# A change to a kernel

A Trainium2 kernel in raw Bass. Each change is traced through the code before it is run; then its result is given, and at the end why.

## The inputs

From the reference program:

~~~python
D_MODEL = 1024
BATCH = 1
SEQ = 256
DEPTH = 4
CHUNK = 64
N_MIXERS = 3
HEAD_DIM = 64
N_HEADS = D_MODEL // HEAD_DIM
D_FF = -(-8 * D_MODEL // (3 * 256)) * 256
RMS_EPS = 1e-6
ROPE_THETA = 10000.0
RW_DECAY_LORA = max(32, int(round(1.8 * D_MODEL ** 0.5 / 32)) * 32)
RW_AAA_LORA = max(32, int(round(1.8 * D_MODEL ** 0.5 / 32)) * 32)
RW_MV_LORA = max(32, int(round(1.3 * D_MODEL ** 0.5 / 32)) * 32)
RW_GATE_LORA = max(32, int(round(0.6 * D_MODEL ** 0.8 / 32)) * 32)
RW_GN_EPS = HEAD_DIM * 1e-5
SB_QBLOCK = 128
DS_TOPK_MAX = 256
DS_IDX_HEADS = 8
DS_IDX_DIM = 64
DS_QBLOCK = CHUNK
DS_IN_WIDTH = 3 * D_MODEL + DS_IDX_HEADS * DS_IDX_DIM + DS_IDX_DIM + DS_IDX_HEADS
N_RWKV = (DEPTH + 2) // 3
N_SB = (DEPTH + 1) // 3
N_DSA = DEPTH // 3
DEPTH_2 = 2
N_HEADS_A = 8
N_HEADS_B = 8
D_A = N_HEADS_A * HEAD_DIM
D_B = N_HEADS_B * HEAD_DIM
D_MIX = D_A + D_B
D_IN = 4 * D_A + 4 * D_B
DILATED_PATTERNS = ((128, 1), (512, 4), (2048, 16))
MOBA_BLOCK = 256
def setup_inputs(seed=0):
    out = dict(first_inputs(seed))
    for name, value in second_inputs(seed + 1).items():
        if name != "x":
            out[name + "_2"] = value
    return out
def setup_inputs(seed=0):
    import zlib
    import numpy as np
    out = dict(_drawn_inputs(seed))
    spreads = {}
    factors = {'norm_mix': 2.905,
     'norm_ffn': 3.805,
     'rw_w1': 8.0,
     'rw_w2': 8.0,
     'rw_a0': 3.064,
     'rw_v0': 8.0,
     'rw_v1': 3.494,
     'rw_v2': 3.455,
     'rw_k_k': 5.496,
     'rw_k_a': 3.096,
     'rw_ln_w': 7.155,
     'rw_ln_b': 6.515,
     'ds_q_norm': 8.0,
     'ds_k_norm': 8.0,
     'pre_norm_gain_2': 3.163,
     'post_norm_gain_2': 19.067,
     'b_ada_2': 3.278}
    for name, (base, spread) in spreads.items():
        noise = np.random.default_rng([zlib.crc32(name.encode()), seed]).standard_normal(out[name].shape)
        drawn = base * np.exp(spread * noise) if base else spread * noise
        out[name] = jnp.asarray(drawn.astype(out[name].dtype))
    for name, factor in factors.items():
        out[name] = (out[name] * factor).astype(out[name].dtype)
    return out
~~~

## The kernel

This version passes the check below. Parts that the changes do not touch are left out, as marked.

~~~python
from contextlib import ExitStack
import numpy as np
import concourse.bass as bass
from concourse import mybir
ALU = mybir.AluOpType
ACT = mybir.ActivationFunctionType
F32 = mybir.dt.float32
F32R = mybir.dt.float32r
I32 = mybir.dt.int32
AX_X = mybir.AxisListType.X
P = 128
D = 1024
S = 256
KD = D // P
# ... lines 15 to 25 left out
def const_table():
# ... lines 27 to 53 left out
    for o in i:
# ... lines 55 to 57 left out
        elif d < 2 * r:
# ... lines 59 to 81 left out
    off, at = {}, 0
# ... lines 83 to 100 left out
    def at(self, name, key):
        return self.sems[name], 1 if self.rehearsal else self.value[name, key]
# ... lines 103 to 105 left out
def build(nc, A, out_ap, OFF, NCONST):
    ctx = ExitStack()
    with ctx:
        def sb(name, shape, dt=F32):
            return ctx.enter_context(nc.sbuf_tensor(name, shape, dt))
        def sem(name):
            return ctx.enter_context(nc.semaphore(name))
# ... lines 113 to 118 left out
        BUF = {}
# ... lines 120 to 135 left out
        rope_keep = sb("rope_keep", [P, 2, S])
        PS2 = [ctx.enter_context(nc.psum_tensor(f"ps{i}", [P, 2, 512], F32)) for i in range(4)]
        PSB = [PS2[i // 2][:, i % 2, :] for i in range(8)]
        book = Book({n: sem(f"s_{n}") for n in ("unit", "mm", "hi", "act", "lo", "dve", "pool")})
        up, at, mark = book.up, book.at, book.mark
        s_raw = [sem(f"s_raw{i}") for i in range(RAW)]
        s_ada = [sem(f"s_ada{i}") for i in range(4)]
        s_tab, s_const, s_rest, s_x, s_pos, s_out = (sem(f"s_{n}") for n in ("tab", "const", "rest", "x", "pos", "out"))
        s_rows = [sem(f"s_rows{i}") for i in range(3)]
        s_down, s_down_g, s_tail, s_lora_up, s_v2 = (sem(f"s_{n}") for n in ("down", "down_g", "tail", "lora_up", "v2"))
        def C(name, a=0, b=None):
            o, n = OFF[name]
            return CT[:, o + a:o + (n if b is None else b)]
# ... lines 149 to 182 left out
        def whole(kn, n):
            return lambda r: r[:, 0:kn * n].rearrange("p (k n) -> p k n", k=kn)
        plan, first_piece = [], {}
        def plan_w(w, c0, count, kt=KD):
            v = wview(w)
            for g in range(count):
                for k0 in range(0, kt, 8):
                    kn = min(8, kt - k0)
                    c = c0 + g * 256
                    plan.append((True, kn, [(whole(kn, 256), v[:, k0:k0 + kn, c:c + 256])]))
# ... lines 193 to 283 left out
        def barrier(e, me, name, others=("mm", "unit", "act", "dve", "pool")):
            mark(me, name)
            if me == "mm":
                mark("unit", name)
            for o in others:
                if o != me and not (me == "mm" and o == "unit"):
                    e.wait_ge(*at(o, name))
        def next_units(kt):
            k = 0
            while k < kt:
                u = cur["unit"]
                cur["unit"] += 1
# ... lines 296 to 300 left out
        def fm_unit(e, key, o, kt, k0, kn, u, src, ready):
            e.wait_ge(book.sems["lo"], u + 1)
# ... lines 303 to 314 left out
            i.then_inc(*up("unit", *([key] if k0 + kn == kt else [])))
# ... lines 316 to 319 left out
        def wide_block(e, key, kt, src, ready, *free):
            o = bank_pair(e, key, *free)
            for k0, kn, u in next_units(kt):
                e.wait_ge(book.sems["lo"], u + 1)
# ... lines 324 to 333 left out
                i.then_inc(*up("unit", *([key] if k0 + kn == kt else [])))
        def tm_block(e, key, src, ready, *free):
            o = bank(e, key, *free)
            for k0, kn, u in next_units(KD):
                e.wait_ge(book.sems["lo"], u + 1)
# ... lines 339 to 350 left out
                i.then_inc(*up("unit", *([key] if k0 + kn == KD else [])))
# ... lines 352 to 356 left out
        def hi(e, count=2):
            for u in range(cur["hi"], min(cur["hi"] + count, len(units))):
                j, k0, kn = units[u]
                e.wait_ge(s_raw[j % RAW], landed[j])
                if u >= UNITS:
                    e.wait_ge(book.sems["unit"], u - UNITS + 1)
                e.activation(wh[:, u % UNITS, 0:kn * 256], raw[:, j % RAW, k0 * 256:(k0 + kn) * 256], ACT.Copy).then_inc(*up("hi"))
                cur["hi"] = u + 1
        def lo(e, count=2):
            for u in range(cur["lo"], min(cur["lo"] + count, len(units))):
                j, k0, kn = units[u]
                e.wait_ge(book.sems["hi"], u + 1)
                e.wait_ge(s_raw[j % RAW], landed[j])
                if u >= UNITS:
                    e.wait_ge(book.sems["unit"], u - UNITS + 1)
                e.tensor_tensor(wl[:, u % UNITS, 0:kn * 256], raw[:, j % RAW, k0 * 256:(k0 + kn) * 256],
                                wh[:, u % UNITS, 0:kn * 256].bitcast(F32), ALU.subtract).then_inc(*up("lo"))
                cur["lo"] = u + 1
# ... lines 375 to 384 left out
        for nm, n in (("norm_mix", 32), ("norm_ffn", 32), ("rw_w0", 16), ("rw_a0", 16), ("rw_k_k", 16), ("rw_k_a", 16)):
# ... lines 386 to 411 left out
        SQ = FM(8)
        ysq = BUF[3][:, 0:1024].rearrange("p (k t) -> p k t", k=KD)
# ... lines 414 to 420 stand in the diff
            e.dma_start(whole(KD, 256)(ada_slot[i]), w).then_inc(s_ada[i % 4], 16)
        down, down_mixed = (BUF[i][:, :].rearrange("p (k n) -> p k n", k=KD) for i in (9, 10))
        tail = BUF[12][:, 1024:2048].rearrange("p (k n) -> p k n", k=KD)
        lora_up, v2_up = BUF[6][:, 1024:2048], v2_rows[32:64, :]
        def load_down(e, n):
            for name, a, z, landed_ in (("rw_w1", 0, 64, s_down), ("rw_a1", 64, 128, s_down), ("rw_g1", 128, 256, s_down_g)):
# ... lines 427 to 437 left out
        def sync_program(e):
# ... lines 439 to 442 left out
            tables = {first_piece["sb"] + 3: ("sb", BUF[12][:, 0:256], "sbb", 256),
                      first_piece["ds"] + 3: ("ds", BUF[9][:, 0:512], "cos1", 512),
                      first_piece["hy", 0] + 3: (("hy", 0), BUF[9][:, 0:768], "dil", 768),
                      first_piece["hy", 1] + 3: (("hy", 1), BUF[9][:, 0:768], "dil", 768)}
            sb0, ffn1 = first_piece["sb"], first_piece["ffn", 1]
            ada_at = {sb0 + 4: (0, 1, 2), sb0 + 10: (3, 4), sb0 + 13: (5, 6), sb0 + 15: (7, 8), sb0 + 16: (9, 10, 11),
                      ffn1 + 5: (12, 13, 14), ffn1 + 12: (15,)}
            def ada_after(i):
                if i < 3:
# ... lines 452 to 461 stand in the diff
                    load_up(e, 0)
                    load_tail(e, 0)
# ... lines 464 to 468 left out
                if j == first_piece["ffn", 0] + RAW + 3:
                    for engine in ("mm", "unit", "act", "dve", "pool"):
                        e.wait_ge(*at(engine, ("ffn", 0)))
                    e.dma_start(pos_i, A["positions_2"].to_broadcast([P, S])).then_inc(s_pos, 16)
                if j == first_piece["ffn", 2] + RAW + 3:
                    for engine in ("mm", "unit", "act", "dve", "pool"):
# ... lines 475 to 480 left out
                if j in tables:
                    stage, dst, name, width = tables[j]
                    for engine in ("mm", "unit", "act", "dve", "pool"):
# ... lines 484 to 489 left out
                if j in ada_at:
                    for i in ada_at[j]:
                        for ev in ada_after(i):
# ... lines 493 to 501 stand in the diff
                    if plan[j - RAW][0]:
                        e.wait_ge(book.sems["lo"], last_unit[j - RAW] + 1)
# ... lines 504 to 559 left out
        def pe_ffn(e, layer):
            h = both(H_)
            mark("mm", ("ffn", layer))
            mark("unit", ("ffn", layer))
            for i in range(11):
# ... lines 565 to 569 left out
                if layer == 1 and i in (4, 8):
                    pe_ada(e, 5 + i // 4)
                if layer == 1 and i in (6, 10):
                    pe_mod(e, 5 + i // 4)
# ... lines 574 to 577 left out
        def pe_ada(e, t):
            o = bank(e, ("ada", t), ("act", ("ada", t)))
            if t == 0:
                e.wait_ge(*at("dve", "scb"))
            blocks = [2 * t, 2 * t + 1]
            for i in blocks:
                e.wait_ge(s_ada[i % 4], 16 * (i // 4 + 1))
            for k in range(KD):
                for c in range(4):
                    w = whole(KD, 256)(ada_slot[blocks[c // 2]])
                    q = e.matmul(o[32 * c:32 * c + 32, 0:128], scb[:, k, :], w[:, k, c % 2 * P:c % 2 * P + P],
                                 start=k == 0, stop=k == KD - 1, skip_group_check=True)
            q.then_inc(*up("mm", ("ada block", 2 * t), ("ada block", 2 * t + 1), ("ada", t)))
        def pe_mod(e, t):
            o = bank(e, ("mod", t), ("dve", ("mod", t)))
            e.wait_ge(*at("act", ("ada", t)))
            e.matmul(o[:, 0:4], ada_rows[:, 0:P], C("sel"), start=True, stop=True,
                     skip_group_check=True).then_inc(*up("mm", ("mod", t)))
# ... lines 596 to 601 left out
        def pe_rwkv(e, layer, n):
# ... lines 603 to 732 left out
            for g in range(4):
                first_products(LEVELS[g])
                values = block_halves(2, 0, g)
                next(values)
# ... lines 737 to 739 left out
                next(values)
# ... lines 741 to 795 left out
                    product(o, j, par, Tt, tile_of(Lk, j, par), True).then_inc(*up("mm", ("u", n, 2 * j, par)))
# ... lines 797 to 902 left out
        def pe_stickbreak(e, layer):
            mark("mm", ("sb", 0))
            mark("unit", ("sb", 0))
            mark("mm", ("tables", "sb"))
            mark("unit", ("tables", "sb"))
            cur["first"] = 4
            q_, k_, V = FM(1), FM(4), TM(5)
            h = parts_of(HH, HL)
            sp_, at_ = sb_pairs(BUF[0]), sb_pairs(BUF[8])
            def block(name, g):
                ready = [[("dve", ("xl", "f", layer - 1, k // 2))] for k in range(KD)] if (name, g) == ("q", 0) else None
                if name == "v":
                    tm_block(e, ("sb", "v", g), h, None, ("dve", ("sb", "v", g)))
# ... lines 916 to 923 left out
            def scores(g):
# ... lines 925 to 927 left out
                for r in range(2):
                    p_ = 2 * g + r
                    for a in range(2):
                        e.matmul(os[r][:, a, 0:256], k_[half(a), p_, 0:128], q_[half(a), p_, :], start=True, stop=False, skip_group_check=True)
                    for a in range(2):
                        e.matmul(os[r][:, a, 256:384], k_[half(a), p_, 128:256], q_[half(a), p_, 128:256], start=False, stop=False, skip_group_check=True)
# ... lines 934 to 938 left out
            def sums(g):
                for r in range(2):
                    p_ = 2 * g + r
                    o = PS2[r]
                    e.wait_ge(*at("dve", ("sb", "sp", p_)))
                    for a in range(2):
                        e.matmul(o[:, a, 0:384], C("ntri"), sp_[r][:, a, :], start=False, stop=False, skip_group_check=True)
                    for a in range(2):
                        i = e.matmul(o[:, a, 128:256], C("nones"), sp_[r][:, a, 256:384], start=False, stop=True, skip_group_check=True)
                    i.then_inc(*up("mm", ("sb", "w", p_)))
            def values(g):
                e.wait_ge(*at("dve", ("sb", "v", g)))
                for r in range(2):
                    p_ = 2 * g + r
                    o = bank(e, ("sb", "o", p_), ("dve", ("sb", "o", p_)))
                    e.wait_ge(*at("act", ("sb", "at", p_)))
                    for a in range(2):
                        hd = (2 * p_ + a) * HD
                        e.matmul(o[half(a), 0:256], V[:, 0, hd:hd + HD], at_[r][:, a, 0:256], start=True, stop=False, skip_group_check=True)
                    for a in range(2):
                        hd = (2 * p_ + a) * HD
                        i = e.matmul(o[half(a), 128:256], V[:, 1, hd:hd + HD], at_[r][:, a, 256:384], start=False, stop=True, skip_group_check=True)
                    i.then_inc(*up("mm", ("sb", "o", p_)))
# ... lines 962 to 966 left out
            scores(0)
            block("q", 1)
            block("k", 1)
            sums(0)
            block("v", 1)
            values(0)
            scores(1)
            pe_ada(e, 0)
            block("q", 2)
            block("k", 2)
            sums(1)
            pe_mod(e, 0)
            block("v", 2)
            values(1)
            scores(2)
            pe_ada(e, 1)
            block("q", 3)
            block("k", 3)
# ... lines 985 to 1004 stand in the diff
            def scores(hh):
                rows_, p_ = slice(64 * (hh % 2), 64 * (hh % 2) + 64), hh // 2
                o = bank(e, (L, "qk", hh), ("dve", (L, "lg", hh)))
                e.matmul(o[:, 0:128], q_[rows_, p_, 0:128], k_[rows_, p_, 0:128], start=True, stop=True, skip_group_check=True)
                e.matmul(o[:, 128:384], q_[rows_, p_, 128:256], k_[rows_, p_, :], start=True, stop=True,
                         skip_group_check=True).then_inc(*up("mm", (L, "qk", hh)))
# ... lines 1011 to 1016 left out
            def values(p_):
                o = bank(e, (L, "pv", p_), ("act", (L, "pv", p_)))
                for hh in (2 * p_, 2 * p_ + 1):
                    rows_ = slice(64 * (hh % 2), 64 * (hh % 2) + 64)
                    e.wait_ge(*at("act", (L, "pT", hh)))
                    e.matmul(o[rows_, 0:256], V[:, 0, hh * HD:hh * HD + HD], pT[hh % 5][:, 0:256], start=True, stop=False, skip_group_check=True)
                    i = e.matmul(o[rows_, 128:256], V[:, 1, hh * HD:hh * HD + HD], pT[hh % 5][:, 256:384], start=False, stop=True, skip_group_check=True)
                i.then_inc(*up("mm", (L, "pv", p_)))
            for i in range(16 + 5):
                if i >= 5 and (i - 5) % 2:
                    values((i - 5) // 2)
                if i < 16:
                    scores(i)
# ... lines 1030 to 1039 stand in the diff
                e.wait_ge(*at(*ev))
            e.matmul(o[:, 0:m * S], C(rot), xs, start=True, stop=True, skip_group_check=True).then_inc(*up("mm", key))
        def pe_dsa(e, layer):
            barrier(e, "mm", ("ds", 0))
            hf, q_, k_, V = FM(0), FM(1), FM(4), TM(5)
# ... lines 1045 to 1048 left out
            mark("unit", ("tables", "ds"))
# ... lines 1050 to 1068 left out
            def norm(name, sq):
# ... lines 1070 to 1074 left out
            def rope(name, dst, g):
                pe_rope(e, ("ds", "rope " + name, g), dst[:, 2 * g:2 * g + 2, :], "rot1", 2, ("dve", ("ds", "norm " + name, g)))
# ... lines 1077 to 1086 left out
            block("k", 0)
            norm("q", FM(11))
            for i in range(1, 4):
# ... lines 1090 to 1107 stand in the diff
            pr = [BUF[7][:, s_ * 768:s_ * 768 + 768].rearrange("p (u x) -> p u x", u=2) for s_ in range(2)]
            pT = [BUF[8][:, s_ * 768:s_ * 768 + 768].rearrange("p (u x) -> p u x", u=2) for s_ in range(2)]
            if layer == 0:
# ... lines 1111 to 1114 left out
            mark("unit", ("tables", L))
            h = parts_of(HH, HL)
            def block(name, g, engine="dve"):
                first = (name, g) == ("q", 0)
                (tm_block if name == "v" else fm_block_8)(e, (L, name, g), h, [[("dve", (L, "hl", k))] for k in range(KD)] if first else None,
# ... lines 1120 to 1122 left out
            def rope(name, g, slot):
                o = bank(e, (L, "rope " + name, g), ("dve", (L, "rope " + name, g)))
                e.wait_ge(*at("dve", (L, "sin " + name, g)))
                e.matmul(o[:, :], C("rot2"), FM(12)[:, 2 * slot:2 * slot + 2, :], start=True, stop=True,
                         skip_group_check=True).then_inc(*up("mm", (L, "rope " + name, g)))
            def scores(p):
                os = [bank(e, (L, "qk", p, u), ("dve", (L, "lg", p, u))) for u in range(2)]
                for name in ("q", "k"):
                    e.wait_ge(*at("dve", (L, "rope " + name, p // 2)))
                for u in range(2):
                    e.matmul(os[u][:, 0:128], q_[half(u), p, 0:128], k_[half(u), p, 0:128], start=True, stop=True, skip_group_check=True)
                for u in range(2):
                    e.matmul(os[u][:, 128:384], q_[half(u), p, 128:256], k_[half(u), p, :], start=True, stop=True,
                             skip_group_check=True).then_inc(*up("mm", (L, "qk", p, u)))
# ... lines 1137 to 1143 left out
            def values(p):
                o = bank(e, (L, "pv", p), ("act", (L, "pv", p)))
                e.wait_ge(*at("act", (L, "v", p // 2)))
                e.wait_ge(*at("act", (L, "pT", p, 1)))
                for u in range(2):
                    hd = (2 * p + u) * HD
                    e.matmul(o[half(u), 0:256], V[:, 0, hd:hd + HD], pT[p % 2][:, u, 0:256], start=True, stop=False, skip_group_check=True)
                for u in range(2):
                    hd = (2 * p + u) * HD
                    i = e.matmul(o[half(u), 128:256], V[:, 1, hd:hd + HD], pT[p % 2][:, u, 256:384], start=False, stop=True, skip_group_check=True)
                i.then_inc(*up("mm", (L, "pv", p)))
# ... lines 1155 to 1160 left out
            scores(0)
            block("k", 1)
            rope("q", 1, 2)
            scores(1)
# ... lines 1165 to 1168 left out
            values(0)
            block("q", 2)
            scores(2)
            values(1)
            block("k", 2)
            rope("q", 2, 0)
            scores(3)
# ... lines 1176 to 1179 left out
            values(2)
            block("q", 3)
            scores(4)
            values(3)
            block("k", 3)
            rope("q", 3, 2)
            scores(5)
# ... lines 1187 to 1190 left out
            values(4)
            block("G", 0, "act")
            scores(6)
            values(5)
            block("G", 1, "act")
            scores(7)
# ... lines 1197 to 1199 left out
            values(6)
            block("G", 3, "act")
            values(7)
# ... lines 1203 to 1238 left out
        def act_add_x(e, tag, layer, gain):
            log_and_exp(e)
            key = "o" if tag == "o" else "d"
            for g in range(4):
                count = 6 if tag == "f" else 2
                hi(e, count if g < 3 else count - 2)
                if tag == "f" and g < 3:
                    e.wait_ge(*at("unit", ("d", layer, g)))
                    e.wait_ge(*(at("dve", ("d", layer, g - 2)) if g > 1 else at("dve", ("ac", layer, 9 + g))))
                    e.activation(two(BUF[6][:, (g % 2) * 512:(g % 2) * 512 + 512]), twin(("d", layer, g))[1], ACT.Copy).then_inc(*up("act", ("d rest", layer, g)))
# ... lines 1249 to 1274 left out
        def act_ada(e, t):
            e.wait_ge(*at("mm", ("ada", t)))
            if t:
                e.wait_ge(*at("mm", ("mod", t - 1)))
            e.activation(ada_rows, PS("ada", t)[:, 0:P], ACT.Copy).then_inc(*up("act", ("ada", t)))
        def act_ffn(e, layer):
# ... lines 1281 to 1283 left out
            def rest(key, i, dst):
                e.wait_ge(*at("unit", (key, layer, i)))
                e.activation(two(dst), twin((key, layer, i))[1], ACT.Copy).then_inc(*up("act", (key + " rest", layer, i)))
            def rounded(i):
                act_split(e, act_[i % 2], hs(2 * i, 2)[0], ("ac", layer, i), ("hh", layer, i))
            for i in range(11):
# ... lines 1290 to 1292 left out
                else:
                    rounded(i - 1)
# ... lines 1295 to 1298 left out
                rest("g", i, sil[i % 2])
                e.wait_ge(*at("dve", ("sl", layer, i)))
                e.activation(sil[i % 2], sil[i % 2], ACT.Silu).then_inc(*up("act", ("silu", layer, i)))
                if layer == 1 and i in (5, 9):
                    act_ada(e, 5 + i // 4)
# ... lines 1304 to 1306 left out
                rest("u", i, act_[i % 2])
            rounded(10)
# ... lines 1309 to 1311 left out
        def act_rwkv(e, layer, n):
# ... lines 1313 to 1315 left out
            R_, k_, v_, cum, a_, vmix, kk, sq = FM(4), FM(5), FM(13), FM(7), FM(8), FM(14), FM(9), FM(6)
            def rounded(m, hi_, g, *free):
                for ev in free:
                    e.wait_ge(*at(*ev))
                e.wait_ge(*at("dve", ("xm", n, m, g)))
                e.activation(pair(hi_, g), mix_slot(g), ACT.Copy).then_inc(*up("act", ("xmh", n, m, g)))
            def prepare(m, hi_):
                for g in range(4):
                    rounded(m, hi_, g)
            def evac(m, g, dst):
                e.wait_ge(*at("unit", ("full", n, m, g)))
# ... lines 1327 to 1371 left out
            evac(1, 0, k_)
# ... lines 1373 to 1383 left out
            for g in range(1, 4):
                evac(1, g, k_)
# ... lines 1386 to 1412 left out
            for g in range(4):
                rounded(2, HH, g, ("unit", ("full", n, 1, 3)))
# ... lines 1415 to 1437 left out
            for g in range(4):
# ... lines 1439 to 1441 left out
                elif n == 0:
# ... lines 1443 to 1533 left out
            act_add_x(e, "o", layer, ("norm_ffn", layer))
        def act_stickbreak(e, layer):
            barrier(e, "act", ("sb", 0))
            mark("act", ("tables", "sb"))
            O = FM(6)
# ... lines 1539 to 1549 left out
            def weights(g):
                for r in range(2):
                    e.wait_ge(*at("mm", ("sb", "w", 2 * g + r)))
                    e.activation(at_[r], PS2[r][:, :, 0:384], ACT.Exp).then_inc(*up("act", ("sb", "at", 2 * g + r)))
            def rounded(g):
                e.wait_ge(*at("dve", ("sb", "o", 2 * g + 1)))
                e.activation(pair(XH, g), O[:, 2 * g:2 * g + 2, :], ACT.Copy).then_inc(*up("act", ("oh", layer, g)))
# ... lines 1557 to 1563 left out
            for g in range(3):
                softened(g)
                hi(e)
                if g:
# ... lines 1568 to 1585 stand in the diff
            for i in range(16 + 5):
                if i >= 5 and (i - 5) % 2:
                    p_ = (i - 5) // 2
# ... lines 1589 to 1599 left out
                if 0 <= i - 3 < 16:
                    hh = i - 3
                    e.wait_ge(*at("mm", (L, "tr", hh)))
# ... lines 1603 to 1609 stand in the diff
            barrier(e, "act", ("ds", 0))
            hf, q_, k_, V, O = FM(0), FM(1), FM(4), TM(5), FM(6)
# ... lines 1612 to 1621 left out
            def block(name, i, dst, sq=None):
                hi(e)
                e.wait_ge(*at("unit", ("ds", name, i)))
# ... lines 1625 to 1629 left out
            def values(i):
                hi(e)
                e.wait_ge(*at("unit", ("ds", "v", i)))
                e.activation(V[:, :, i * 256:i * 256 + 256], PS("ds", "v", i)[:, :].rearrange("p (j c) -> p j c", j=2), ACT.Copy).then_inc(*up("act", ("ds", "v", i)))
            def norm(name):
                for g in range(4):
                    if name == "k":
                        e.wait_ge(*at("dve", ("ds", "norm q", 3)))
# ... lines 1638 to 1650 left out
            block("q", 0, q_, FM(11))
# ... lines 1652 to 1656 left out
            for i in range(1, 4):
                block("q", i, q_, FM(11))
            block("k", 0, k_, FM(7))
            norm("q")
            for i in range(1, 4):
                block("k", i, k_, FM(7))
            values(0)
            norm("k")
            for i in range(1, 4):
                values(i)
            barrier(e, "act", ("ds", 1))
            act_softmax_attn(e, "ds", O)
# ... lines 1669 to 1674 stand in the diff
            V, O, G, y, hf = TM(5), FM(6), FM(10), FM(1), FM(7)
            lg, pr, pT = ([BUF[b][:, s_ * 768:s_ * 768 + 768].rearrange("p (u x) -> p u x", u=2) for s_ in range(2)] for b in (0, 7, 8))
            act_rstd(e, (L, "rms"))
# ... lines 1678 to 1681 left out
            def value_block(g):
                e.wait_ge(*at("unit", (L, "v", g)))
                e.activation(V[:, :, g * 256:g * 256 + 256], PS(L, "v", g)[:, :].rearrange("p (j c) -> p j c", j=2), ACT.Copy).then_inc(*up("act", (L, "v", g)))
            def block(name, g, dst, f=ACT.Copy):
                e.wait_ge(*at("unit", (L, name, g)))
# ... lines 1687 to 1871 left out
        def dve_add_x(e, tag, layer, gain):
            key = "o" if tag == "o" else "d"
            for g in range(4):
# ... lines 1875 to 1877 left out
                if tag == "f" and g < 3:
                    e.wait_ge(*at("act", ("d rest", layer, g)))
# ... lines 1880 to 1882 left out
                else:
                    e.wait_ge(*at("unit", (key, layer, g)))
# ... lines 1885 to 1894 left out
        def dve_ffn(e, layer):
# ... lines 1896 to 1898 left out
            def rest(i):
                dve_lo_part(e, act_[i % 2], hs(2 * i, 2), ("act", ("hh", layer, i)), ("hl", layer, i))
            for i in range(11):
# ... lines 1902 to 1905 left out
                e.wait_ge(*at("act", ("g rest", layer, i)))
# ... lines 1907 to 1909 left out
                if i:
                    rest(i - 1)
# ... lines 1912 to 1919 left out
                if layer == 1 and i == 7:
                    dve_mod(e, 6)
# ... lines 1922 to 1924 left out
                e.wait_ge(*at("act", ("u rest", layer, i)))
# ... lines 1926 to 1928 left out
            rest(10)
            if layer == 1:
                dve_mod(e, 7)
            dve_add_x(e, "f", layer, ("norm_mix", 1) if layer == 0 else None)
        def dve_mod(e, t):
            e.wait_ge(*at("mm", ("mod", t)))
            l_, a_ = t // 6, 4 * (t % 6)
            c_b = COL["b_ada_2"] + 4 * t
            e.tensor_tensor(mod[:, l_, a_:a_ + 4], PS("mod", t)[:, 0:4], cols[:, c_b:c_b + 4], ALU.add).then_inc(*up("dve", ("mod", t)))
        def dve_rwkv(e, layer, n):
            h, d = FM(0), FM(1)
            R_, k_, cum, a_, vmix, kk = FM(4), FM(5), FM(7), FM(8), FM(14), FM(9)
# ... lines 1941 to 1954 left out
            def prepare(m, hl, *free):
                def rest(g):
                    dve_lo_part(e, mix_slot(g), (pair(hl[0], g), pair(hl[1], g)), ("act", ("xmh", n, m, g)), ("xml", n, m, g))
                for ev in free:
                    e.wait_ge(*at(*ev))
                for g in range(4):
# ... lines 1961 to 1969 left out
                    if g:
                        rest(g - 1)
                rest(3)
            def new_key(g):
# ... lines 1974 to 1982 left out
                e.tensor_tensor(k_[:, c, :], k_[:, c, :], mix_slot(g), ALU.mult).then_inc(*up("dve", ("k2", n, g)))
# ... lines 1984 to 2001 left out
            def key_decay(hf):
                c = slice(4 * hf, 4 * hf + 4)
                e.wait_ge(*at("dve", ("k2", n, 2 * hf + 1)))
                e.tensor_tensor(Wi[:, c, :], k_[:, c, :], Wi[:, c, :], ALU.mult).then_inc(*up("dve", ("K", n, hf)))
# ... lines 2006 to 2011 left out
            def own_term(hf):
                e.wait_ge(*at("dve", ("R", n, hf)))
                for k in range(4 * hf, 4 * hf + 4):
                    i = e.scalar_tensor_tensor(out=term[:, k, :], in0=R_[:, k, :], scalar=col("rw_r_k", k, n), in1=k_[:, k, :], op0=ALU.mult, op1=ALU.mult)
                i.then_inc(*up("dve", ("term", n, hf)))
            def value_mix(g):
                c = slice(2 * g, 2 * g + 2)
                v = two(PS("full", n, 2, g)[:, :])
                e.wait_ge(*at("unit", ("full", n, 2, g)))
# ... lines 2021 to 2053 left out
            prepare(2, (HH, HL), ("unit", ("full", n, 1, 3)), ("dve", ("k2", n, 3)))
# ... lines 2055 to 2176 left out
            dve_add_x(e, "o", layer, ("norm_ffn", layer))
# ... lines 2178 to 2180 left out
        def dve_stickbreak(e, layer):
            barrier(e, "dve", ("sb", 0))
            mark("dve", ("tables", "sb"))
            q_, k_, V, O = FM(1), FM(4), TM(5), FM(6)
            ex, sp_ = sb_pairs(BUF[7]), sb_pairs(BUF[0])
            rt = small[:, 96:98]
            def block(name, g):
                dst, scale = (q_, 0.125) if name == "q" else (k_, 1.0)
                e.wait_ge(*at("unit", ("sb", name, g)))
                e.scalar_tensor_tensor(out=dst[:, 2 * g:2 * g + 2, :], in0=two(PS("sb", name, g)[:, :]), scalar=scale, in1=rb,
                                       op0=ALU.mult, op1=ALU.mult).then_inc(*up("dve", ("sb", name, g)))
            def value_block(g):
                e.wait_ge(*at("unit", ("sb", "v", g)))
# ... lines 2194 to 2196 left out
            def soft(g):
                for r in range(2):
                    e.wait_ge(*at("act", ("sb", "l", 2 * g + r)))
                    e.scalar_tensor_tensor(out=sp_[r], in0=PS2[r][:, :, 0:384], scalar=0.0, in1=ex[r], op0=ALU.max,
                                           op1=ALU.add).then_inc(*up("dve", ("sb", "sp", 2 * g + r)))
# ... lines 2202 to 2204 left out
                    e.tensor_copy(O[:, p_, :], PS("sb", "o", p_)[:, 0:256]).then_inc(*up("dve", ("sb", "o", p_)))
            def rest(g):
                dve_lo_part(e, O[:, 2 * g:2 * g + 2, :], (pair(XH, g), pair(XL, g)), ("act", ("oh", layer, g)), ("ol", layer, g))
# ... lines 2208 to 2213 left out
            e.tensor_copy(rt.unsqueeze(2), PS("sb", "rt")[:, 0:2 * P].rearrange("p (j c) -> p j c", j=2)[:, :, 0:1]).then_inc(*up("dve", ("sb", "rt")))
# ... lines 2215 to 2218 left out
            for g in range(3):
                soft(g)
                block("q", g + 1)
                lo(e)
# ... lines 2223 to 2243 stand in the diff
                if 0 <= i - 1 < 16:
                    hh = i - 1
# ... lines 2246 to 2253 left out
                if 0 <= i - 2 < 16:
                    hh = i - 2
                    s_ = hh % 5
                    e.wait_ge(*at("act", (L, "exp", hh)))
                    e.reciprocal(RS[s_], SM[s_]).then_inc(*up("dve"))
# ... lines 2259 to 2265 stand in the diff
            e.wait_ge(*at("mm", key))
            for ev in free:
# ... lines 2268 to 2279 left out
        def dve_modulated_input(e, L, layer):
            hf = FM(7)
            def rest(k):
                e.wait_ge(*at("act", (L, "hh", k)))
                e.scalar_tensor_tensor(out=FR(HL)[:, k, :], in0=hf[:, k, :], scalar=mod[:, layer, k:k + 1], in1=FR(HH)[:, k, :].bitcast(F32),
                                       op0=ALU.add, op1=ALU.subtract).then_inc(*up("dve", (L, "hl", k)))
            e.wait_ge(*at("act", ((L, "rms"), "rstd")))
            for k in range(KD):
                e.scalar_tensor_tensor(out=hf[:, k, :], in0=X[:, k, :], scalar=gp[:, k:k + 1], in1=rstd[:, :],
                                       op0=ALU.mult, op1=ALU.mult).then_inc(*up("dve", (L, "h", k)))
                if k:
                    rest(k - 1)
            rest(7)
        def dve_dsa(e, layer):
            barrier(e, "dve", ("ds", 0))
            q_, k_, O = FM(1), FM(4), FM(6)
# ... lines 2296 to 2303 left out
            def rope(name, g, m=2):
                key = ("ds", "rope " + name, g) if g is not None else ("ds", "rope " + name)
                s_ = len(ropes) % 4
                dve_rope(e, key, s_, sin1, m, *([("pool", ropes[-4])] if len(ropes) >= 4 else []))
                ropes.append(key)
            def norm(name, dst):
                gcol = cols[:, COL[f"ds_{name}_norm"]:COL[f"ds_{name}_norm"] + 1]
                for g in range(4):
                    e.wait_ge(*at("act", ("ds", "rn " + name, g)))
                    e.wait_ge(*at("act", ("ds", "sq " + name, 3)))
                    e.scalar_tensor_tensor(out=dst[:, 2 * g:2 * g + 2, :], in0=dst[:, 2 * g:2 * g + 2, :], scalar=gcol, in1=rn[:, 2 * g:2 * g + 2, :],
                                           op0=ALU.mult, op1=ALU.mult).then_inc(*up("dve", ("ds", "norm " + name, g)))
# ... lines 2316 to 2348 left out
            norm("q", q_)
            for g in range(3):
# ... lines 2351 to 2369 stand in the diff
            lg, pr = ([BUF[b][:, s_ * 768:s_ * 768 + 768].rearrange("p (u x) -> p u x", u=2) for s_ in range(2)] for b in (0, 7))
            c_ = COL["pre_norm_gain_2"] + layer * 8
# ... lines 2372 to 2379 left out
            def block(name, g, dst, slot):
                o = two(PS(L, name, g)[:, :])
                e.wait_ge(*at("unit", (L, name, g)))
                e.tensor_tensor(FM(12)[:, 2 * slot:2 * slot + 2, :], o, angles(sin2), ALU.mult).then_inc(*up("dve", (L, "sin " + name, g)))
                e.tensor_tensor(dst[:, 2 * g:2 * g + 2, :], o, angles(cos2), ALU.mult).then_inc(*up("dve", (L, name, g)))
            def rope(name, g, dst):
                x = dst[:, 2 * g:2 * g + 2, :]
                key = (L, "rope " + name, g)
                e.wait_ge(*at("dve", (L, name, g)))
                e.wait_ge(*at("mm", key))
                e.tensor_tensor(x, x, two(PS(*key)[:, :]), ALU.add).then_inc(*up("dve", key))
            def soft(p):
                s_ = p % 2
                st = stats(s_)
                if p >= 2:
                    e.wait_ge(*at("act", (L, "exp", p - 2)))
                for u in range(2):
                    e.wait_ge(*at("mm", (L, "qk", p, u)))
                    e.tensor_tensor(lg[s_][:, u, :], PS(L, "qk", p, u)[:, 0:384], dil if p < 4 else cau, ALU.add).then_inc(*up("dve", (L, "lg", p, u)))
                e.wait_ge(*at("dve", (L, "lg", p, 1)))
                e.tensor_reduce(st[:, 0:2], lg[s_][:, :, 0:128], AX_X, ALU.max)
                e.tensor_reduce(st[:, 2:4], lg[s_][:, :, 128:384], AX_X, ALU.max).then_inc(*up("dve"))
                e.wait_ge(*now("dve"))
                e.tensor_scalar(st[:, 4:8], st[:, 0:4], -0.125, None, ALU.mult).then_inc(*up("dve", (L, "nm", p)))
            def norm(p):
# ... lines 2405 to 2424 left out
            block("q", 0, q_, 0)
            lo(e)
            block("k", 0, k_, 1)
            rope("q", 0, q_)
            lo(e)
            rope("k", 0, k_)
            lo(e)
            block("q", 1, q_, 2)
            e.wait_ge(s_tab, 64 + 16 * layer)
            soft(0)
            lo(e)
            norm(0)
            block("k", 1, k_, 3)
            rope("q", 1, q_)
            soft(1)
            lo(e)
            norm(1)
            rope("k", 1, k_)
            lo(e)
            block("q", 2, q_, 0)
            soft(2)
            lo(e)
            norm(2)
            block("k", 2, k_, 1)
            rope("q", 2, q_)
            soft(3)
            lo(e)
            norm(3)
            rope("k", 2, k_)
            lo(e)
            block("q", 3, q_, 2)
            soft(4)
            lo(e)
            norm(4)
            block("k", 3, k_, 3)
            rope("q", 3, q_)
            soft(5)
            lo(e)
            norm(5)
            rope("k", 3, k_)
            lo(e)
            soft(6)
            lo(e)
            norm(6)
            soft(7)
            lo(e)
            norm(7)
# ... lines 2472 to 2545 left out
        def pool_dsa(e, layer):
# ... lines 2547 to 2549 left out
            q_, k_ = FM(1), FM(4)
# ... lines 2551 to 2559 left out
            for name, dst in (("q", q_), ("k", k_)):
                for g in range(4):
                    e.wait_ge(*at("dve", ("ds", "norm " + name, g)))
# ... lines 2563 to 2581 left out
        def begin(rehearsal):
            book.begin(rehearsal)
            cur.update(bank=0, first=0, unit=0, raw=0, hi=0, lo=0, rope=0)
# ... lines 2585 to 2589 left out
        block = ctx.enter_context(nc.Block())
# ... lines 2591 to 2605 left out
_INS = ["x", "norm_mix", "norm_ffn", "ffn_w_gu", "ffn_w_down", "rw_mix", "rw_w_rkv", "rw_w0", "rw_w1", "rw_w2", "rw_a0",
# ... lines 2607 to 2625 left out
~~~

## The check

Each version is built for the chip and then run in the instruction-level simulator with its race detector on. The run must end, and the outputs must be finite and agree with the reference within bounds. A version can fail by a data race, a semaphore race, a deadlock, NaN or inf, wrong values, a read of memory that it has not written, or a refusal by the build. The simulator fills memory that was never written with NaN and refuses most reads of bytes that still belong to an earlier tile. The race detector takes semaphore waits and drains, with what follows from them, as order. Queue order serves between TensorE's matmuls and transposes, except in the row-tile case below; on another engine it does not order a compute instruction's write after an earlier compute instruction's read, whatever the distance. It also counts as data races, when nothing orders them, two engines on one PSUM bank and 32-partition quadrant, reads included; two matmuls from different row tiles of one tiling mode into one bank and quadrant; and two Pool instructions in which different Q7 cores both read or both write the same 16 partitions, the cores being counted from each operand's start partition. A wait on an engine's compute instruction covers its earlier compute instructions. Most reads of SBUF or PSUM bytes last written under another tensor's name are refused, padding included.

## Change 1, to the kernel above

~~~diff
--- before.py
+++ after.py
@@ -414,7 +414,7 @@
         yrn = [b.rearrange("p (k t) -> p k t", k=KD) for b in (BUF[3][:, 1024:2048], BUF[12][:, 0:1024])]
         edec = float(np.exp(-0.5))
         ident = C("ident")
-        ada_slot = [BUF[i] for i in (9, 10, 11, 9, 10, 11, 9, 10, 11, 2, 9, 10, 7, 9, 10, 7, 11, 14, 2, 11, 14, 2, 11, 14)]
+        ada_slot = [BUF[i] for i in (9, 10, 11, 9, 10, 11, 9, 10, 13, 1, 4, 2, 7, 9, 10, 7, 11, 14, 2, 11, 14, 2, 11, 14)]
         ada_rows = BUF[12][:, 768:896]
         def ada_load(e, i):
             w = wview(A["w_ada_2"][i // 12])[:, :, (i % 12) * 256:(i % 12) * 256 + 256]
@@ -452,10 +452,10 @@
                     return ("mm", ("sb", 0)), ("unit", ("sb", 0))
                 if i < 9 or i == 15:
                     return (("mm", ("ada block", i - 3)),)
-                if i == 9:
+                if i < 11:
+                    return (("mm", ("sb", "z", 7)),)
+                if i == 11:
                     return (("unit", ("sb", "v", 3)),)
-                if i < 12:
-                    return (("mm", ("ada block", i - 4)),)
                 return (("mm", ("ffn", 1)),)
             for j in range(len(plan)):
                 if j == 1:
@@ -493,9 +493,12 @@
                             e.wait_ge(*at(*ev))
                         ada_load(e, i)
                 if j == first_piece["ds out"] + RAW + 1:
-                    e.wait_ge(*at("mm", ("ds", "rope k", 3)))
                     for i in range(16, 24):
-                        if i >= 19:
+                        if i == 16:
+                            e.wait_ge(*at("dve", ("ds", "norm k", 3)))
+                        elif i == 18:
+                            e.wait_ge(*at("unit", ("ds", "v", 3)))
+                        elif i >= 19:
                             e.wait_ge(*at("mm", ("ada block", i - 3)))
                         ada_load(e, i)
                 if j >= RAW:
@@ -985,20 +988,20 @@
             sums(2)
             pe_mod(e, 1)
             pe_ada(e, 2)
+            scores(3)
             block("v", 3)
             values(2)
-            scores(3)
             pe_mod(e, 2)
             pe_ada(e, 3)
+            sums(3)
             pe_mod(e, 3)
             pe_ada(e, 4)
-            sums(3)
+            values(3)
             pe_mod(e, 4)
             pe_ada(e, 5)
-            values(3)
-            pe_mod(e, 5)
             cur["first"] = 0
             pe_out_proj(e, layer, parts_of(XH, XL), [[("dve", ("ol", layer, k // 2))] for k in range(KD)])
+            pe_mod(e, 5)
         def pe_softmax_attn(e, L, q_, k_, V):
             pr = [BUF[7][:, i * 384:(i + 1) * 384] for i in range(5)]
             pT = [BUF[8][:, i * 384:(i + 1) * 384] for i in range(5)]
@@ -1030,10 +1033,12 @@
                 if 0 <= i - 3 < 16:
                     turn(i - 3)
                 if L == "ds" and i % 4 == 0 and i:
-                    if i > 4:
+                    if 4 < i < 20:
                         pe_mod(e, 6 + i // 4)
-                    if i < 20:
+                    if i < 16:
                         pe_ada(e, 7 + i // 4)
+            if L == "ds":
+                pe_ada(e, 11)
         def pe_rope(e, key, xs, rot, m, *ready):
             o = bank(e, key, ("dve", key))
             for ev in ready:
@@ -1090,18 +1095,18 @@
                 block("k", i)
                 rope("q", q_, i - 1)
             tm_block(e, ("ds", "v", 0), h, None, ("act", ("ds", "v", 0)))
+            rope("q", q_, 3)
             norm("k", FM(7))
-            tm_block(e, ("ds", "v", 1), h, None, ("act", ("ds", "v", 1)))
-            rope("q", q_, 3)
-            for i in (2, 3):
+            for i in range(1, 4):
                 tm_block(e, ("ds", "v", i), h, None, ("act", ("ds", "v", i)))
-                rope("k", k_, i - 2)
-            rope("k", k_, 2)
-            rope("k", k_, 3)
+                if i < 3:
+                    rope("k", k_, 2 * i - 2)
+                    rope("k", k_, 2 * i - 1)
             barrier(e, "mm", ("ds", 1))
             pe_softmax_attn(e, "ds", q_, k_, V)
             barrier(e, "mm", ("ds", 2))
             pe_out_proj(e, layer, parts_of(XH, XL), [[("dve", ("ol", layer, k // 2))] for k in range(KD)])
+            pe_mod(e, 11)
         def pe_hybrid(e, layer):
             L = ("hy", layer)
             q_, k_, V = FM(1), FM(4), TM(5)
@@ -1568,18 +1573,19 @@
                     act_ada(e, g - 1)
                 hi(e)
                 weights(g)
-                hi(e)
+                if g < 2:
+                    hi(e)
+            act_ada(e, 2)
             softened(3)
-            act_ada(e, 2)
+            hi(e)
+            rounded(0)
+            rounded(1)
             act_ada(e, 3)
+            weights(3)
+            rounded(2)
             act_ada(e, 4)
-            weights(3)
-            for g in range(3):
-                if g == 0:
-                    e.wait_ge(*at("mm", ("ada block", 8)))
-                rounded(g)
+            rounded(3)
             act_ada(e, 5)
-            rounded(3)
             act_add_x(e, "o", layer, ("norm_ffn", layer))
         def act_softmax_attn(e, L, O):
             lg, pr, pT = ([BUF[b][:, i * 384:(i + 1) * 384] for i in range(5)] for b in (0, 7, 8))
@@ -1603,7 +1609,7 @@
                     if hh >= 5:
                         e.wait_ge(*at("mm", (L, "pv", (hh - 5) // 2)))
                     e.activation(pT[hh % 5], PS(L, "tr", hh)[:, 0:384], ACT.Copy).then_inc(*up("act", (L, "pT", hh)))
-                if L == "ds" and i % 4 == 0 and 4 <= i < 20:
+                if L == "ds" and i % 4 == 0 and 4 <= i < 16:
                     act_ada(e, 7 + i // 4)
             e.wait_ge(*at("act", (L, "pv", 7)))
         def act_dsa(e, layer):
@@ -1669,6 +1675,7 @@
             barrier(e, "act", ("ds", 2))
             for g in range(4):
                 e.activation(pair(XH, g), O[:, 2 * g:2 * g + 2, :], ACT.Copy).then_inc(*up("act", ("oh", layer, g)))
+            act_ada(e, 11)
             act_add_x(e, "o", layer, ("norm_ffn", layer))
         def act_hybrid(e, layer):
             L = ("hy", layer)
@@ -2223,21 +2230,23 @@
                 block("k", g + 1)
                 if g:
                     dve_mod(e, g - 1)
+                if g == 2:
+                    soft(3)
                 lo(e)
                 value_block(g + 1)
                 heads_out(g)
                 if g < 2:
                     lo(e)
             dve_mod(e, 2)
-            soft(3)
+            rest(0)
+            rest(1)
+            rest(2)
             dve_mod(e, 3)
-            dve_mod(e, 4)
-            for g in range(3):
-                rest(g)
             heads_out(3)
             rest(3)
+            dve_mod(e, 4)
+            dve_add_x(e, "o", layer, ("norm_ffn", layer))
             dve_mod(e, 5)
-            dve_add_x(e, "o", layer, ("norm_ffn", layer))
         def dve_softmax_attn(e, L, bias):
             lg, pr = ([BUF[b][:, i * 384:(i + 1) * 384] for i in range(5)] for b in (0, 7))
             for i in range(16 + 5):
@@ -2259,7 +2268,7 @@
                     e.wait_ge(*now("dve"))
                     e.tensor_scalar(pr[s_][:, 0:128], pr[s_][:, 0:128], RS[s_][:, 0:1], None, ALU.mult)
                     e.tensor_scalar(pr[s_][:, 128:384], pr[s_][:, 128:384], RS[s_][:, 1:2], None, ALU.mult).then_inc(*up("dve", (L, "pr", hh)))
-                if L == "ds" and i % 4 == 0 and 8 <= i:
+                if L == "ds" and i % 4 == 0 and 8 <= i < 20:
                     dve_mod(e, 6 + i // 4)
         def dve_rope(e, key, slot, sin, m, *free):
             tw = FM(12)[:, 2 * slot:2 * slot + m, :]
@@ -2351,19 +2360,19 @@
                 lo(e)
                 rope("q", g)
             lo(e)
+            rope("q", 3)
             norm("k", k_)
-            lo(e)
-            rope("q", 3)
             for g in range(2):
                 lo(e)
-                rope("k", g)
-            rope("k", 2)
-            rope("k", 3)
+                rope("k", 2 * g)
+                rope("k", 2 * g + 1)
+            lo(e)
             barrier(e, "dve", ("ds", 1))
             dve_softmax_attn(e, "ds", lambda hh: dsb)
             barrier(e, "dve", ("ds", 2))
             dve_out_split(e, layer, O)
             dve_add_x(e, "o", layer, ("norm_ffn", layer))
+            dve_mod(e, 11)
         def dve_hybrid(e, layer):
             L = ("hy", layer)
             q_, k_, O, G, y = FM(1), FM(4), FM(6), FM(10), FM(1)
~~~

### Trace

Step 1, the hunks.
- `ada_slot`: entries 8 to 11 move from BUF 11, 2, 9, 10 to BUF 13, 1, 4, 2.
- `ada_after`: loads 9 and 10 wait on `("sb", "z", 7)`, and load 11 on unit `("sb", "v", 3)`. The waits of 10 and 11 on ada blocks 6 and 7 go.
- Sync, "ds out": load 16 waits on dve norm k 3, load 18 on unit ds v 3, and 19 onward on ada block i-3.
- `pe_stickbreak`: `scores(3)` goes before `block("v", 3)`, `sums(3)` and `values(3)` move among ada 3 to 5, and mod 5 follows the projection.
- `pe_softmax_attn` and `pe_dsa`: ada 11 follows the loop, mod 11 follows the projection, and the ropes are reordered.
- `act_stickbreak`: one hi moves, roundings move earlier, and the wait on ada block 8 goes.
- `act_softmax_attn` and `act_dsa`: `act_ada(11)` comes after the XH copies.
- DVE: `soft(3)` enters trip g=2, rests and mods are reordered, and dsa gets the matching reorder.

Step 2, progress in stickbreak. PE now runs sums(2), mod 1, ada 2, scores(3), block v3, values(2). DVE in trip 2 runs soft(2), the q3 and k3 blocks, mod 1, soft(3), lo. Does soft(3) wait on something behind the delayed lo? It waits on act `("sb", "l", 7)`. ACT reaches softened(3) after weights(2) and `act_ada(2)`. Those need sums(2) and ada 2, both ahead of block v3 on PE. Blocks q3 and k3 were consumed by DVE before soft(3), so their lo units were already produced. ACT's moved hi comes after softened(3), which needs only scores(3). No cycle shows. The number of hi calls stays the same.

Step 3, progress of the ada loads. The positions are `sb0 + 13: (5, 6)`, `sb0 + 15: (7, 8)` and `sb0 + 16: (9, 10, 11)`. Load 8 waits on block 5, that is ada 2. Loads 9 and 10 wait on z 7, after ada 2 on PE. Load 11 waits on the v3 units, and ada 5 is the first to need it. The stickbreak projections take twelve pieces and the out projection four, so v3's piece lies before sb0+16. No deadlock is visible.

Step 4, slot bytes. BUF[1] is q and BUF[4] is k in stickbreak, and z 7 marks the last scores, so both are free of q and k readers then. BUF[2] keeps its old condition, v3. BUF[11] now carries block 5 last. `act_ada(2)` waits on mm ada 2, which covers blocks 4 and 5, before `rounded(0)`. That stands in for the removed wait if XH lies on BUF[11]. The definition of XH is left out.

Step 5, BUF[13]. `act_rwkv` has `v_ ... = FM(13)` and `vmix = FM(14)`. Layer 3 is a second rwkv layer and mixes values. If layer 0's values stay in BUF[13] until then, load 8 overwrites them. The old slot list never used BUF 13, and the printed semaphore names include none for spilling such a tensor. The body of `value_mix` is left out, so this is a possible wrong-values fault that the printed lines do not settle.

Step 6, the semaphores of the loads. `ada_load` increments `s_ada[i % 4]` by 16. PE waits `s_ada[i % 4], 16 * (i // 4 + 1)`. Load i therefore shares its semaphore with load i-4, and unless PE already knows the count that it waits for to be met, load i must be issued only after load i-4 is known to be complete or after PE's wait for it. Taken by hand:
- Load 4 (sem 0) waits on block 1. Ada 0 waited for load 0. Ordered.
- Load 6 (sem 2) waits on block 3. Ada 1 waited for load 2. Ordered.
- Load 8 (sem 0) waits on block 5. Ada 2 waited for load 4. Ordered.
- Load 9 (sem 1) waits on z 7. Ada 2 precedes scores(3) on PE and waited for load 5. Ordered.
- Load 10 (sem 2) waits on z 7. Load 6 is consumed by ada 3. Is ada 3 ahead of z 7? PE has `scores(3)`, `block("v", 3)`, `values(2)`, `pe_mod(e, 2)`, `pe_ada(e, 3)`. It is not.

Step 7, following load 10. Load 6 is issued on sync at sb0+13 and load 10 at sb0+16, with no printed wait on `s_ada[2]` between. The raw-slot waits in that loop concern `lo`. PE's first wait for load 6 is `s_ada[2] >= 32` in ada 3. After load 2 the value is 16. Loads 6 and 10 may then both be in flight, each adding up to 16. The Trainium skill's page "DMA: Bandwidth & Descriptors" warns of this: two DMAs in flight on one semaphore let a wait pass before the earlier has fully landed, and one queue does not order their completions. Load 10 waits on nothing that follows load 6's completion. In the old code load 10 waited on block 6, which was this missing order.

Step 8, load 11 (sem 3) against load 7. Load 11 waits on unit v3, which PE issues before `values(2)` and ada 3. Load 7 is also consumed by ada 3, through `s_ada[3] >= 32`. The same missing order appears again. The old wait on block 7 was removed.

Step 9, the later loads. In dsa load 16 (sem 0) follows load 12, consumed by ada 6 in ffn 1. Loads 17 and 18 follow 13 and 14, consumed there too. Load 19 (sem 3) waits on block 16, and load 15 was consumed in ffn 1. Load 20 waits on block 17, so load 16 is known complete. These are ordered, and so are 21 to 23 by the same spacing.

Step 10, ada 11 and mod 11 in dsa. PE ada 11 comes before barrier ds 2, and ACT writes XH after it, so a slot shared with XH is free. `act_ada(11)` waits on mod 10, issued at i = 16 since `4 < i < 20` gives 6+4. Mods 8, 9 and 10 come at i = 8, 12 and 16, and mod 11 after the projection. DVE matches with `8 <= i < 20` and a final `dve_mod(e, 11)`. Ada 8, 9 and 10 at i = 4, 8 and 12 match ACT's `4 <= i < 16`. The counts agree.

Step 11, weighing. The missing order between loads 6 and 10, and 7 and 11, on `s_ada[2]` and `s_ada[3]` follows from printed lines on every schedule. For loads 7 and 11 it is met in stickbreak, at ada 3's wait. The possible loss of layer 0's values in BUF[13] would show only in layer 3. The forecast is a semaphore race first. The partly landed weights it could expose would be a data race on the same wait and rank next.

Verdict before the run: it fails with a semaphore race (chance of passing: 5 in 100).

### Result

The version failed with a semaphore race.

~~~text
SemaphoreRace: PE (I-5139) waits for semaphore $113 s_ada3 >= 32, which can be met by SP (I-24709) (incremented it to 32) and also by SP (I-24719) (incremented it to 48): on hardware the wait may pass after either.
~~~

## Trying a fix

Steps 6 to 8 found this fault. The message names load 7 (SP I-24709, to 32) and load 11 (SP I-24719, to 48) on `s_ada3`; step 7's twin on `s_ada[2]` is unreported. Loads 10 and 11 need their waits on ada blocks 6 and 7 again.

~~~diff
--- before.py
+++ after.py
@@ -453,8 +453,8 @@
                 if i < 9 or i == 15:
                     return (("mm", ("ada block", i - 3)),)
-                if i < 11:
+                if i == 9:
                     return (("mm", ("sb", "z", 7)),)
-                if i == 11:
-                    return (("unit", ("sb", "v", 3)),)
+                if i < 12:
+                    return ("unit", ("sb", "v", 3)), ("mm", ("ada block", i - 4))
                 return (("mm", ("ffn", 1)),)
             for j in range(len(plan)):
~~~

Ada 3 marks blocks 6 and 7 after its waits for 32, so the increments of loads 10 and 11 follow those waits. Ada 3 also follows `scores(3)` and `block("v", 3)` on PE, so BUF 4 and BUF 2 stay covered. Sync now stops at `sb0 + 16` until ada 3, as the earlier kernel did for load 10, so a cycle is unlikely. The larger risk is a fault hidden behind this one: BUF 13 may hold layer 0's values, or an early rounding may meet a slot still read. Chance of passing: 60 in 100.

The patched version gave wrong values.

~~~text
output 0 (1, 256, 1024): relative error 1.093e+00 (under 2e-2 is asked for); farthest at (0, 107, 10): 119.82852172851562 for -63.36795425415039
~~~

### A second try, on top of the first

The semaphore race is gone, and the wrong values it hid now show: output 0 has relative error 1.093, over 2e-2. With no race reported, an ordered overwrite is the likely cause. Step 5 raised one: the change put load 8 in BUF 13, while `act_rwkv` has `v_` at `FM(13)`. Layer 0 likely keeps its values there for layer 3; load 8 would destroy them in stickbreak, long before that read. The unprinted body of `value_mix` would settle it. Load 8 needs another buffer. Its old BUF 11 clashes with the earlier roundings if XH lies there. BUF 1 and BUF 4 are free from z 7, so loads 8 and 9 can take them, both being for ada 4. Load 10 returns to its old BUF 9, whose last reader, block 6, it already awaits.

~~~diff
--- before.py
+++ after.py
@@ -415,5 +415,5 @@
         edec = float(np.exp(-0.5))
         ident = C("ident")
-        ada_slot = [BUF[i] for i in (9, 10, 11, 9, 10, 11, 9, 10, 13, 1, 4, 2, 7, 9, 10, 7, 11, 14, 2, 11, 14, 2, 11, 14)]
+        ada_slot = [BUF[i] for i in (9, 10, 11, 9, 10, 11, 9, 10, 4, 1, 9, 2, 7, 9, 10, 7, 11, 14, 2, 11, 14, 2, 11, 14)]
         ada_rows = BUF[12][:, 768:896]
         def ada_load(e, i):
@@ -446,12 +446,12 @@
                       first_piece["hy", 1] + 3: (("hy", 1), BUF[9][:, 0:768], "dil", 768)}
             sb0, ffn1 = first_piece["sb"], first_piece["ffn", 1]
-            ada_at = {sb0 + 4: (0, 1, 2), sb0 + 10: (3, 4), sb0 + 13: (5, 6), sb0 + 15: (7, 8), sb0 + 16: (9, 10, 11),
+            ada_at = {sb0 + 4: (0, 1, 2), sb0 + 10: (3, 4), sb0 + 13: (5, 6), sb0 + 15: (7,), sb0 + 16: (8, 9, 10, 11),
                       ffn1 + 5: (12, 13, 14), ffn1 + 12: (15,)}
             def ada_after(i):
                 if i < 3:
                     return ("mm", ("sb", 0)), ("unit", ("sb", 0))
-                if i < 9 or i == 15:
+                if i < 8 or i == 15:
                     return (("mm", ("ada block", i - 3)),)
-                if i == 9:
+                if i < 10:
                     return (("mm", ("sb", "z", 7)),)
                 if i < 12:
~~~

Load 8 now waits for z 7, which follows ada 2 and its counted wait for load 4, so semaphore 0 stays ordered. At `sb0 + 16` it adds no hold that load 9 did not already bring there. Ada 4 gets BUF 4 and BUF 1, and ada 5 gets BUF 9 and BUF 2. BUF 13 is then untouched by the loads. The remaining risk is that another overwritten tensor caused the values, since the deciding bodies are left out. Chance of passing: 80 in 100.

The patched version passed the check.

The patched version passed, but it was not run on a chip. Waits on ada blocks 6 and 7 cure the race. The pass without BUF 13 agrees with the second cause, which rests on left-out lines; its changes of slot, position and wait ran only together. Loads 10 and 11 give up the earlier start that the change gave them, and load 8 moves from `sb0 + 15` to `sb0 + 16` and waits for z 7. The reordered scores, mods and ropes stay.

## Why change 1 failed

For a wait for at least a count that the waiting engine does not already know to be met, a DMA load's increment that it did not count must be ordered after the wait or after the increments that it counted. The page "DMA: Bandwidth & Descriptors" of the Trainium skill gives the ground: two DMAs in flight on one semaphore let a wait pass before the earlier has landed. Before the change, the line `return (("mm", ("ada block", i - 4)),)` gave loads 10 and 11 that order.

The second fault has another rule. A buffer that a later layer still reads is not free, however well its semaphores are ordered, and a race detector is silent on an ordered overwrite. The old `ada_slot` had no entry for BUF 13, which protected it. The runs agree with layer 0's values being kept there, though the reading lines are left out.

By that page a chip could be harmed by the race too, since PE could multiply weights of load 7 that had not all arrived. No chip run shows it.

The trace in hindsight. The forecast of the failure was right. Step 8 decided it: it takes load 11 against load 7 on sem 3. Step 7 worked out the mechanism on loads 6 and 10. The message names only `s_ada3`, so the `s_ada[2]` pair stays a reading of the code, not run separately; the first try's waits order it as well.

Step 5 named what then showed: with the race gone the values were wrong, and the patched version, in which no load uses BUF 13, passed. Step 11 instead ranked next a data race on partly landed weights; both later versions had the waits on blocks 6 and 7 back, so their runs do not test that. Step 4 left the definition of XH open, and it stays open.

To carry over. When a change relaxes what a DMA load waits for, check for each load that its increments are ordered after the wait that counts the previous load on the same semaphore, or after the increments which that wait counts, separately from whether its buffer is free. When a change moves a load to another buffer, check that nothing later, in this layer or another, still reads what that buffer holds; an ordered overwrite raises no race.
